# A change to a kernel

A Trainium2 kernel in raw Bass. Each change is traced through the code before it is run; then its result is given, and at the end why.

## The inputs

From the reference program:

~~~python
D_MODEL = 1024
BATCH = 1
SEQ = 512
DEPTH = 1
ATT_PATTERNS = ((128, 1), (512, 4), (2048, 16))
ATT_GROUPS = len(ATT_PATTERNS)
ATT_HEADS = 8
ATT_HEAD_DIM = 64
ATT_WIDTH = ATT_HEADS * ATT_HEAD_DIM
ATT_BLOCK = 128
RWKV_WIDTH = D_MODEL
RWKV_HEAD_DIM = 64
RWKV_HEADS = RWKV_WIDTH // RWKV_HEAD_DIM
DECAY_LORA = 64
AAA_LORA = 64
GATE_LORA = 160
D_FF = 2816
CONV_WIDTH = 3
N_BRANCHES = 2
ATT_IN = ATT_GROUPS * 3 * ATT_WIDTH
RWKV_IN = 3 * RWKV_WIDTH + DECAY_LORA + AAA_LORA + GATE_LORA
GATE_IN = N_BRANCHES * D_MODEL
N_IN = ATT_IN + RWKV_IN + GATE_IN
RMS_EPS = 1e-6
GN_EPS = 64e-5
CHUNK = 64
Q_BLOCK = 128
MLA_HEADS = 8
MLA_NOPE = 64
MLA_ROPE = 32
MLA_QK = MLA_NOPE + MLA_ROPE
MLA_V = 64
Q_LORA = 256
KV_LORA = 128
ROPE_BASE = 10000.0
CA_HEADS = 8
CA_HEAD_DIM = 64
LEFT_CHUNKS = 8
BAND = (LEFT_CHUNKS + 1) * CHUNK
MAX_REL = 256
MLA_WIDTH = MLA_HEADS * MLA_V
CA_WIDTH = CA_HEADS * CA_HEAD_DIM
N_GROUPS = 4
EXPERTS_PER_GROUP = 8
TOP_K = 2
EXPERT_FF = 256
def setup_inputs(seed=0):
    out = dict(first_inputs(seed))
    for name, value in second_inputs(seed + 1).items():
        if name != "x":
            out[name + "_2"] = value
    return out
def setup_inputs(seed=0):
    import zlib
    import numpy as np
    out = dict(_drawn_inputs(seed))
    spreads = {}
    factors = {'norm1_w': 2.967,
     'b_gate': 4.536,
     'w2': 7.34,
     'a0': 4.233,
     'k_k': 4.53,
     'k_a': 3.9,
     'lnx_w': 4.505,
     'lnx_b': 7.19,
     'conv_b': 3.769,
     'g_mix_2': 4.79,
     'g_q_2': 8.0,
     'g_kv_2': 8.0,
     'b_rg_2': 18.691,
     'b_re_2': 17.972,
     'g_final_2': 7.793,
     'g_ffn_2': 5.404}
    for name, (base, spread) in spreads.items():
        noise = np.random.default_rng([zlib.crc32(name.encode()), seed]).standard_normal(out[name].shape)
        drawn = base * np.exp(spread * noise) if base else spread * noise
        out[name] = __import__('jax').numpy.asarray(drawn.astype(out[name].dtype))
    for name, factor in factors.items():
        out[name] = (out[name] * factor).astype(out[name].dtype)
    return out
~~~

## The kernel

This version passes the check below. Parts that the changes do not touch are left out, as marked.

~~~python
from contextlib import ExitStack
import numpy as np
import concourse.bass as bass
from concourse import mybir
F32 = mybir.dt.float32
F32R = mybir.dt.float32r
I32 = mybir.dt.int32
ACT = mybir.ActivationFunctionType
ALU = mybir.AluOpType
AX = mybir.AxisListType
P = 128
T = 512
D = 1024
KT = D // P
R = 4
SLOT = 2048
# ... lines 17 to 24 left out
FF = 2816
FT = FF // P
# ... lines 27 to 34 left out
def shape_constants():
# ... lines 36 to 66 left out
    add("rows", np.broadcast_to(SLOTS * np.arange(32)[None, :], (P, 32)))
# ... lines 68 to 70 left out
PHASES = [("ada1", 24), ("lora", 2), ("rkv", 12), ("rw_out", 8), ("qk", 12), ("v", 6), ("at_out", 8), ("w_o", 4),
          ("up", 22), ("down", 12), ("ada2", 24), ("in2", 9), ("lat2", 14), ("mla_out", 8), ("band_out", 8),
          ("w_out2", 4), ("moe", 96)]
FIRST, _n = {}, 0
for _name, _k in PHASES:
    FIRST[_name] = _n
    _n += _k
STREAMED = (1, 0, 2)
# ... lines 79 to 102 left out
def build(nc, a, stop=99):
    with ExitStack() as ctx:
        offset_of = {}
        def sb(name, shape, dt=F32):
            offset_of[name] = -(-nc.sbuf_base // 32) * 32
# ... lines 108 to 110 left out
        ring = sb("ring", [P, R, SLOT])
# ... lines 112 to 116 left out
        arena = sb("arena", [P, 37888])
        ps = ctx.enter_context(nc.psum_tensor("ps", [P, 8, 512], F32))
        def area(at, *dims):
            n = int(np.prod(dims))
            v = arena[:, at:at + n]
            if len(dims) == 1:
                return v
            if len(dims) == 2:
                return v.rearrange("p (a b) -> p a b", b=dims[1])
            return v.rearrange("p (a b c) -> p a b c", b=dims[1], c=dims[2])
# ... lines 127 to 141 left out
        W2A2 = area(36352, D)
        G2 = area(20480, 2, D)
        ytmp = [[area(22528 + (s * 3 + i) * T, T) for i in range(3)] for s in range(2)]
        merged = area(30720, KT, T)
        gate = area(28416, 2, T)
        QK = area(0, 24, T)
        VT = area(12288, 4, 1536)
# ... lines 149 to 155 stand in the diff
            return nc.alloc_sbuf_tensor_at(name, [P, *shape], F32R, offset=at)
# ... lines 157 to 162 stand in the diff
        QA, KA = area(6656, 8, T), area(10752, 8, T)
        VA = area(14848, 4, T)
        QB, KB, VB = area(16896, 4, T), area(18944, 4, T), area(20992, 4, T)
        BT = area(23040, 8, T)
        CH = area(27136, T)
        COS, SIN = area(27648, T), area(28160, T)
        PROB2 = ([area(28672 + i * T, T) for i in range(2)], [area(at, T) for at in (29696, 36352)],
# ... lines 170 to 188 left out
        SEL, F1, F2 = [area(15136 + 128 * i_, 4, 32) for i_ in range(3)]
# ... lines 190 to 192 left out
        WGT, ROW0, RANK2, RANK_IN, WGT_IN = [area(15804 + 8 * i_, 8) for i_ in range(5)]
# ... lines 194 to 200 left out
        RSTD = sb("rstd", [P, T])[:, :]
        full = [sem(f"full{i}") for i in range(R)]
        half_done = sem("half_done")
        freed = {"A": sem("freed_by_act"), "D": sem("freed_by_dve")}
        act_link, dve_link, pool_link = sem("act_link"), sem("dve_link"), sem("pool_link")
# ... lines 206 to 216 left out
        y_added, centred, y_sq, y_root, y_final = [sem(n) for n in (
            "y_added", "centred", "y_squared", "y_rooted", "y_final")]
# ... lines 219 to 222 left out
        h_piece, h_high, w_high, w_low = [sem(n) for n in ("h_piece", "h_high_made", "weights_high_made", "weights_low_made")]
        convd, silud, hidd = sem("conv_scaled"), sem("silu_ready"), sem("hidden_ready")
# ... lines 225 to 238 left out
        HALVES = {"ada1": (0, 1), "lora": (0, 3), "rkv": (0, 24), "rw_out": (8, 8), "qk": (12, 12), "v": (6, 6),
                  "at_out": (8, 8), "w_o": (0, 8), "up": (0, 44), "down": (0, 8),
                  "ada2": (0, 1), "in2": (9, 8), "lat2": (14, 14), "mla_out": (8, 8), "band_out": (8, 8),
                  "w_out2": (0, 8), "moe": (0, 8)}
        BEFORE, na, nd = {}, 0, 0
        for ph, _k in PHASES:
            BEFORE[ph] = {"A": na, "D": nd}
            x_, y_ = HALVES.get(ph, (0, 0))
            na, nd = na + x_, nd + y_
        def full_value(m):
            up0, up1 = FIRST["up"], FIRST["up"] + 22
            ups = sum(1 for x in range(up0, min(m, up1 - 1) + 1) if x % R == m % R)
            return 16 * (m // R + 1 + ups)
        def drain_psum(pe, phase):
            for e in "AD":
                if BEFORE[phase][e]:
                    pe.wait_ge(freed[e], BEFORE[phase][e])
# ... lines 256 to 265 left out
        def parts1(unit, i):
# ... lines 267 to 270 left out
            for g in range(3):
# ... lines 272 to 276 left out
                vals += [VT[:, kt, g * T + h * 64:g * T + h * 64 + 64] for kt in range(lo // P, hi // P)]
            return {"scores": scores, "tiles": len(vals), "values": vals, "masks": maskl,
                    "out": slice(h * 64, h * 64 + 64), "scale": 0.125}
        def parts_mla(unit, i):
            qt, h = unit
            n_ = (qt + 1) * P
            return {"scores": [(0, [(QA[0:96, h, qt * P:n_], KA[0:96, h, 0:n_])], i % 2, n_)], "tiles": qt + 1,
                    "values": [VA[:, kt, h * 64:h * 64 + 64] for kt in range(qt + 1)],
                    "masks": [CH[:, 384 - qt * P:T]], "out": slice(h * 64, h * 64 + 64), "scale": 96 ** -0.5}
        def parts_band(unit, i):
            qt, h = unit
            n_, r = (qt + 1) * P, slice(h % 2 * 64, h % 2 * 64 + 64)
            return {"scores": [(0, [(QB[r, h // 2, qt * P:n_], KB[r, h // 2, 0:n_])], i % 2, n_)], "tiles": qt + 1,
                    "values": [VB[:, kt, h * 64:h * 64 + 64] for kt in range(qt + 1)],
                    "masks": [BT[:, h, 384 - qt * P:T]], "out": slice(h * 64, h * 64 + 64), "scale": 0.125}
        TURNED = []
        for parts_, us_ in ((parts1, units), (parts_mla, units), (parts_band, units)):
            for i_, u_ in enumerate(us_):
# ... lines 295 to 297 left out
        def _(sp):
            for src, dst in ((a["consts"][:, 0:CONST_AT["near"][0]], const[:]), (a["cols"], cols[:])):
                sp.dma_start(dst, src).then_inc(got_const, 16)
            xv = a["x"].rearrange("(k p) t -> p k t", p=P)
            n = [0]
            def load(src, parts=P):
                m = n[0]
                n[0] += 1
                if m >= R:
                    sp.wait_ge(half_done, 2 * (m - R) + 2)
                size = src.shape[1] * src.shape[2]
                dst = ring[0:parts, m % R, 0:size].rearrange("p (k c) -> p k c", c=src.shape[2])
                sp.dma_start(dst, src).then_inc(full[m % R], 16)
            def wcols(w, c0, nc_=256):
                return w.rearrange("(k p) c -> p k c", p=P)[:, :, c0:c0 + nc_]
            def stream(w, count, at=0, step=256):
                first = n[0]
                wv = w.rearrange("(k p) c -> p k c", p=P)
                with sp.Fori(0, count // R) as i:
                    for j in range(R):
                        m = first + j
                        sp.wait_ge(half_done, i * (2 * R) + (2 * (m - R) + 2))
                        sp.dma_start(ring[:, m % R, :].rearrange("p (k c) -> p k c", c=256),
                                     wv[:, :, bass.ds(i * (R * 256) + (at + j * 256), 256)]).then_inc(full[m % R], 16)
# ... lines 322 to 349 left out
            for g in range(3):
# ... lines 351 to 353 left out
                if g == 0:
                    sp.wait_ge(half_done, 2 * FIRST["qk"])
# ... lines 356 to 371 left out
            def up_load(m, j):
                for g in range(2):
                    dst = ring[:, m % R, :].rearrange("p (g k c) -> p g k c", g=2, c=P)[:, g]
                    sp.dma_start(dst, upv[:, g, :, j]).then_inc(full[m % R], 8 * 2)
            with sp.Fori(0, 5) as i:
                for j in range(R):
                    m = first + j
                    sp.wait_ge(half_done, i * (2 * R) + (2 * (m - R) + 2))
                    up_load(m, bass.ds(i * (R * P) + j * P, P))
            for j in range(20, 22):
                m = first + j
                sp.wait_ge(half_done, 2 * (m - R) + 2)
# ... lines 384 to 415 left out
            sp.wait_ge(half_done, 2 * first)
            sp.wait_ge(rounds_ready, 1)
            rounds = sp.value_load(NRD[0:1, 0:1].bitcast(I32), min_val=1, max_val=T // SLOTS)
            with sp.Fori(0, rounds) as r:
                with sp.Fori(0, 8) as i:
                    for j in range(4):
                        step = r * 32 + i * 4 + j
                        for part, w, c_ in ((0, gv, 256), (1, uv, 256), (2, wd, D)):
                            m = first + 3 * j + part
                            sp.wait_ge(*((down_made, step + 1), (gu_done, step * 2 + 1), (gu_done, step * 2 + 2))[part])
                            sp.dma_start(ring[:, m % R, :].rearrange("p (k c) -> p k c", c=c_),
                                         w[:, bass.ds(i * 4 + j, 1)].rearrange("p e k c -> p (e k) c")).then_inc(full[m % R], 16)
# ... lines 428 to 431 left out
        def _(pe):
            n = [0]
            def slot():
                m = n[0]
                n[0] += 1
                pe.wait_ge(full[m % R], full_value(m))
                return m
            def half(m, hf, bank, rhs, width=P, kts=KT, out=None, start=True, stop=True, inc=1, cols_=256, slot_=None):
                w = ring[:, m % R, 0:kts * cols_].rearrange("p (k c) -> p k c", c=cols_)
                dst = ps[0:width, bank, :] if out is None else out
                for k in range(kts):
                    mm = pe.matmul(dst, w[:, k, hf * P:hf * P + width], rhs(k),
                                   start=(start and k == 0), stop=(stop and k == kts - 1))
                mm.then_inc(half_done, inc)
            def wait_bank(phase, hh, who):
# ... lines 447 to 455 left out
            def ada(block_no, cvec):
# ... lines 457 to 461 left out
                def one_slot(i, s_):
                    m = first + s_
                    pe.wait_ge(full[m % R], i * 16 + full_value(m))
# ... lines 465 to 468 left out
                    mm.then_inc(half_done, 2)
# ... lines 470 to 530 left out
            for q in range(4):
# ... lines 532 to 539 left out
                def projected(m, hf, i):
                    hh = q * 6 + i
                    if hh >= 4:
                        pe.wait_ge(freed["D"], BEFORE["rkv"]["D"] + hh - 3)
# ... lines 544 to 559 left out
                pe.wait_ge(freed["D"], BEFORE["rkv"]["D"] + 6 * q + 6)
# ... lines 561 to 624 left out
            def y_state(j):
                if j >= 2:
                    pe.wait_ge(y_final, j - 1)
# ... lines 628 to 655 left out
            pe.wait_ge(y_final, 8)
            def gated_projection(phase, rhs, kts):
                drain_psum(pe, phase)
                for g in range(4):
                    m = slot()
                    for hf in range(2):
                        i = 2 * g + hf
                        if i >= 2:
                            pe.wait_ge(freed["A"], BEFORE[phase]["A"] + i - 1)
                        half(m, hf, i % 2, h_)
                    m = slot()
                    for hf in range(2):
                        i = 2 * g + hf
                        if i >= 2:
                            pe.wait_ge(freed["D"], BEFORE[phase]["D"] + i - 1)
                        half(m, hf, 2 + i % 2, rhs, kts=kts)
# ... lines 672 to 674 left out
            def alternate(phase, hh):
                if hh >= 4:
                    e = "AD"[hh % 2]
                    pe.wait_ge(freed[e], BEFORE[phase][e] + (hh - 4) // 2 + 1)
            drain_psum(pe, "qk")
            for t in range(12):
                m = slot()
                for hf in range(2):
                    alternate("qk", 2 * t + hf)
                    half(m, hf, (2 * t + hf) % 4, h_)
            def token_major(phase, count):
                drain_psum(pe, phase)
                for t in range(count):
                    m = slot()
                    w = ring[:, m % R, :].rearrange("p (k c) -> p k c", c=256)
                    for hf in range(2):
                        hh = 2 * t + hf
                        alternate(phase, hh)
                        for tt in range(2):
                            tok = (2 * hf + tt) * P
                            for k in range(KT):
                                mm = pe.matmul(ps[:, hh % 4, tt * 256:tt * 256 + 256], hT[:, k, tok:tok + P],
                                               w[:, k, :], start=(k == 0), stop=(k == KT - 1))
                        mm.then_inc(half_done, 1)
            token_major("v", 6)
            drain_psum(pe, "at_out")
            def attend(u0, us, parts_of, s_banks):
                def scores(i):
# ... lines 703 to 705 left out
                    for q_, ks, bk, n_ in parts_of(us[i], i)["scores"]:
                        for t_, (l, x) in enumerate(ks):
# ... lines 708 to 722 left out
                def weigh(i):
# ... lines 724 to 728 left out
                    for t_, v in enumerate(vs):
# ... lines 730 to 759 left out
            for t in range(4):
                m = slot()
                for hf in range(2):
                    hh = 2 * t + hf
                    if hh >= 4:
                        pe.wait_ge(freed["D"], BEFORE["w_o"]["D"] + hh - 3)
                    half(m, hf, hh % 4, lambda k: merged[:, k, :])
# ... lines 767 to 770 left out
            def up_slot(m, fv, hbase):
                pe.wait_ge(w_low, fv)
                for g in range(2):
                    wl, wh = [v.rearrange("p (g k c) -> p g k c", g=2, c=P)[:, g]
                              for v in (W_LOW[:, m % R, :], W_HIGH[:, (m - first) % 2, :])]
                    if hbase is not None:
                        pe.wait_ge(freed["D"], hbase + g)
                    for k in range(KT):
                        for i_, (w_, x_) in enumerate(((wl, H_HIGH), (wh, H_LOW), (wh, H_HIGH))):
                            mm = pe.matmul(ps[:, (2 * (m - first) + g) % 4, :], w_[:, k, :], x_[:, k, :],
                                           start=(k == 0 and i_ == 0), stop=(k == KT - 1 and i_ == 2))
                    mm.then_inc(half_done, 1)
            D0 = BEFORE["up"]["D"]
            for j in range(2):
                up_slot(first + j, j + 1, None)
            with pe.Fori(0, 5) as i:
                for j in range(2, 2 + R):
                    m = first + j
                    up_slot(m, i * R + (j + 1), i * (2 * R) + (D0 + 2 * j - 3))
            n[0] += 22
            pe.wait_ge(hidd, FT)
# ... lines 792 to 804 stand in the diff
            pe.wait_ge(silu_c, 1)
            drain_psum(pe, "ada2")
            ada(1, lambda k: C2S[:, k:k + 1])
            pe.wait_ge(normed, 4)
            drain_psum(pe, "in2")
            o = 0
            for t in range(7):
                m = slot()
                for hf in range(1 if t == 2 else 2):
                    alternate("in2", o)
                    half(m, hf, o % 4, h_, cols_=P if t == 2 else 256, inc=2 if t == 2 else 1)
                    o += 1
            def token_slots(phase, o, count, src, kts):
                for t in range(count):
                    m = slot()
                    w = ring[:, m % R, 0:kts * 256].rearrange("p (k c) -> p k c", c=256)
                    for hf in range(2):
                        alternate(phase, o)
                        for tt in range(2):
                            tok = (2 * hf + tt) * P
                            for k in range(kts):
                                mm = pe.matmul(ps[:, o % 4, tt * 256:tt * 256 + 256], src(k)[:, tok:tok + P],
                                               w[:, k, :], start=(k == 0), stop=(k == kts - 1))
                        mm.then_inc(half_done, 1)
# ... lines 829 to 837 left out
            for h in range(8):
                m = slot()
                for hf in range(2):
                    alternate("lat2", o)
                    half(m, hf, o % 4, lambda k: QL[:, k, :], width=96, kts=2)
                    o += 1
            for t in range(4):
                m = slot()
                for hf in range(2):
                    alternate("lat2", o)
                    w = ring[:, m % R, 0:P]
                    pe.matmul(ps[0:64, o % 4, :], w[:, hf * 64:hf * 64 + 64], KV, start=True, stop=True).then_inc(half_done, 1)
# ... lines 850 to 860 left out
            for t in range(4):
                m = slot()
                for hf in range(2):
                    hh = 2 * t + hf
                    if hh >= 4:
                        pe.wait_ge(freed["D"], BEFORE["w_out2"]["D"] + hh - 3)
                    half(m, hf, hh % 4, lambda k: merged2[:, k, :])
# ... lines 868 to 906 left out
            with pe.Fori(0, rounds) as r:
                with pe.Fori(0, 8) as i:
                    for j in range(4):
# ... lines 910 to 913 left out
                        for part in range(2):
                            m = first + 3 * j + part
                            pe.wait_ge(full[m % R], r * 384 + i * 48 + full_value(m))
                            w = ring[:, m % R, :].rearrange("p (k c) -> p k c", c=256)
                            for f in range(2):
                                for k in range(KT):
                                    mm = pe.matmul(ps[:, 2 + par, (2 * part + f) * SLOTS:(2 * part + f + 1) * SLOTS],
# ... lines 921 to 925 left out
                        pe.wait_ge(full[m % R], r * 384 + i * 48 + full_value(m))
# ... lines 927 to 929 left out
                        w = ring[:, m % R, :].rearrange("p (k c) -> p k c", c=D)
# ... lines 931 to 936 left out
            for k in range(KT):
                if k >= 2:
                    pe.wait_ge(freed["D"], BEFORE["moe"]["D"] + k - 1)
# ... lines 940 to 944 left out
        def _(act):
            lk = Link(act, act_link)
            act.wait_ge(got_const, 32)
            def norm_squares(k_norm, src):
                act.activation(hT, src, ACT.Square).then_inc(squared, 1)
            def norm_root(k_norm):
                act.wait_ge(summed, k_norm + 1)
                act.activation(RSTD, ps[:, 6, :], ACT.Sqrt, scale=1.0 / D, bias=EPSC).then_inc(rooted, 1)
            def copy_rows(phase, i, slots_):
                for s_ in slots_:
                    act.wait_ge(half_done, i * 8 + (2 * FIRST[phase] + 2 * s_ + 2))
                    act.activation(MROW[0:1, s_ % 4, :], ps[0:1, s_ % 4, 0:256], ACT.Copy).then_inc(row_copied, 1)
            def modulation_rows(phase, squares, root):
                copy_rows(phase, 0, range(2))
                with act.Fori(0, 2) as i:
                    copy_rows(phase, i, range(2, 6))
                squares()
                copy_rows(phase, 0, range(10, 14))
                root()
                with act.Fori(0, 2) as i:
                    copy_rows(phase, i, range(14, 18))
                copy_rows(phase, 0, range(22, 24))
            act.wait_ge(mod_ready, 1)
            act.activation(small[:, 5:6], ZERO, ACT.Copy).then_inc(row_copied, 2)
            def squares0():
                act.wait_ge(got_x, 16)
                norm_squares(0, x_in)
            modulation_rows("ada1", squares0, lambda: norm_root(0))
            if stop < 1:
                return
# ... lines 975 to 981 stand in the diff
            act.wait_ge(freed["D"], BEFORE["lora"]["D"] + 3)
            act.activation(GLO, GLO, ACT.Sigmoid).then_inc(act_link, 1)
            act.activation(GLO2[0:32], GLO2[0:32], ACT.Sigmoid).then_inc(act_link, 1)
            act.wait_ge(act_link, 3)
            act.activation(ZSINK, ZERO, ACT.Copy).then_inc(lora_ready, 1)
            np_ = len(PRODUCTS)
            def made_wait(q, name, s):
                act.wait_ge(made, 2 * np_ * q + 2 * PNAMES.index(name) + s + 1)
            def empty_half(q, name, s, dst):
                made_wait(q, name, s)
                act.activation(dst[0:64], ps[0:64, 4 + 2 * s, :], ACT.Copy).then_inc(emptA, 1)
            for q in range(4):
# ... lines 994 to 1002 left out
                def scale_own(i):
                    part, hf = STREAMED[i // 2], i % 2
                    act.wait_ge(half_done, 2 * FIRST["rkv"] + q * 6 + i + 1)
                    o = part * 8 + 2 * q + hf
                    act.activation(tmp[hf][part], ps[:, (q * 6 + i) % 4, :], ACT.Identity,
# ... lines 1008 to 1034 left out
                for s in range(2):
                    j = 2 * q + s
                    made_wait(q, "y0", s)
                    act.activation(Y0[0:64, j, :], ps[0:64, 4 + 2 * s, :], ACT.Copy).then_inc(emptA, 1)
                for s in range(2):
                    j = 2 * q + s
                    made_wait(q, "h", s)
                    act.activation(ST[0:64, :, j, :], chunks(ps[0:64, 4 + 2 * s, :]), ACT.Copy).then_inc(emptA, 1)
# ... lines 1043 to 1049 left out
            def y_roots(j):
                act.wait_ge(var_made, j + 1)
                if j >= 2:
                    act.wait_ge(y_final, j - 1)
# ... lines 1054 to 1059 left out
            def gates(phase, at):
                for g in range(4):
                    for hf in range(2):
                        i = 2 * g + hf
                        act.wait_ge(half_done, 2 * FIRST[phase] + 4 * g + hf + 1)
                        if i >= 2:
                            act.wait_ge(freed["D"], BEFORE[phase]["D"] + i - 1)
                        elif i == 0:
# ... lines 1068 to 1075 stand in the diff
            act.wait_ge(freed["D"], BEFORE["qk"]["D"])
            for i in range(12):
                act.wait_ge(half_done, 2 * FIRST["qk"] + 2 * i + 1)
                act.activation(QK[:, 2 * i, :], ps[:, 2 * i % 4, :], ACT.Copy).then_inc(freed["A"], 1)
            for i in range(6):
                act.wait_ge(half_done, 2 * FIRST["v"] + 2 * i + 1)
                act.activation(VT[:, 0:2, i * 256:i * 256 + 256], ps[:, 2 * i % 4, :].rearrange("p (a b) -> p a b", b=256),
                               ACT.Copy).then_inc(freed["A"], 1)
            turn_n = [0]
            def attend(u0, us, parts_of, prob, probT, OT):
# ... lines 1086 to 1091 left out
                def copies(i):
# ... lines 1093 to 1096 left out
                    for t_ in range(0, n_, 4):
# ... lines 1098 to 1101 left out
                        act.activation(probT[u % 2][:, t_ * P:(t_ + k) * P], ps[:, 4 + g % 2, 0:k * P], ACT.Copy).then_inc(turnedS, 1)
                def out_copy(i):
# ... lines 1104 to 1106 left out
                    act.activation(OT[:, :, qt * P:qt * P + P], ps[:, 3, :].rearrange("p (a b) -> p a b", b=P),
                                   ACT.Copy).then_inc(oready, 1)
# ... lines 1109 to 1119 left out
                return
            act.wait_ge(freed["D"], BEFORE["up"]["D"])
            act.wait_ge(half_done, 2 * FIRST["up"])
            norm_squares(1, xT)
            norm_root(1)
            up_first = FIRST["up"]
            def weights_high(j, i=0):
# ... lines 1127 to 1132 stand in the diff
                act.wait_ge(h_piece, k + 1)
                act.activation(H_HIGH[:, k, :], hT[:, k, :], ACT.Copy).then_inc(h_high, 1)
            act.wait_ge(normed, 2)
            H0 = 2 * FIRST["up"]
            D0 = BEFORE["up"]["D"]
            def up_scale(jj, hb, cb):
                for g in range(2):
                    act.wait_ge(half_done, hb(2 * jj + g + 1))
                    if jj >= 2:
                        act.wait_ge(hidd, cb(jj - 1))
                    act.activation(cvt[jj % 2][g], ps[:, (2 * jj + g) % 4, :], ACT.Identity,
                                   scale=up_col(2, g, jj, cb), bias=up_col(3, g, jj, cb)).then_inc(convd, 1)
            def up_silu(jj, hb, cb, db):
                act.wait_ge(freed["D"], db(2 * jj + 1))
                act.activation(sil[:, jj % 2, :], cvt[jj % 2][0], ACT.Silu).then_inc(silud, 1)
            def up_col(tap, g, jj, cb):
                base = (COL_AT["conv_w"] + tap * 44 if tap < 3 else COL_AT["conv_b"]) + g * FT
                i = cb(jj)
                return cols[:, base + i:base + i + 1] if isinstance(i, int) else cols[:, bass.ds(i + base, 1)]
            ident_ = (lambda v: H0 + v), (lambda v: v), (lambda v: D0 + v)
            for jj in range(2):
                up_scale(jj, ident_[0], ident_[1])
                weights_high(jj + 2)
                up_silu(jj, *ident_)
            with act.Fori(0, 4) as i:
                for jj in range(2, 2 + R):
                    f = (lambda v: i * 8 + (H0 + v)), (lambda v: i * 4 + v), (lambda v: i * 8 + (D0 + v))
                    up_scale(jj, f[0], f[1])
                    weights_high(jj + 2, i)
# ... lines 1162 to 1170 stand in the diff
            if stop < 5:
                return
            act.activation(C2S, col("c_2", 0, 8), ACT.Silu).then_inc(silu_c, 1)
            def squares3():
                act.wait_ge(normed, 3)
                norm_squares(3, xT)
            modulation_rows("ada2", squares3, lambda: norm_root(3))
            act.wait_ge(angled, 1)
            act.activation(ANG[:, 0:2, :], ANG[:, 0:2, :], ACT.Sin, bias=ZERO).then_inc(rotated, 1)
            def psum_out(phase, o, dst, src, v):
                act.wait_ge(half_done, 2 * FIRST[phase] + v)
                act.activation(dst, src, ACT.Copy).then_inc(freed["A"], 1)
# ... lines 1183 to 1191 left out
            act.wait_ge(freed["D"], BEFORE["in2"]["D"] + 1)
# ... lines 1193 to 1208 left out
            act.wait_ge(freed["D"], BEFORE["moe"]["D"])
            act.wait_ge(half_done, 2 * FIRST["moe"])
# ... lines 1211 to 1216 left out
            for g in range(8):
                act.wait_ge(h2_made, g + 1)
                act.activation(H2T[:, g // 2, g % 2 * 512:g % 2 * 512 + 512], ps[:, 4 + g % 2, :], ACT.Copy).then_inc(h2_ready, 1)
            for b in range(2):
                act.activation(SINK[:, b:b + 1], ZERO, ACT.Copy).then_inc(copied["A"], 1)
                act.activation(SINK[:, 2 + b:3 + b], ZERO, ACT.Copy).then_inc(y_stored[b], 16)
# ... lines 1223 to 1225 left out
            def tokens(value, par, hf):
                act.wait_ge(gathered, value)
                act.activation(XE[:, par, 4 * hf:4 * hf + 4].rearrange("p k s -> p (k s)"), ps[:, hf, :], ACT.Copy).then_inc(xe_ready, 1)
            tokens(1, 0, 0)
            tokens(2, 0, 1)
            with act.Fori(0, rounds) as r:
                with act.Fori(0, 8) as i:
                    for j in range(4):
# ... lines 1234 to 1240 left out
                        act.activation(YO[0:SLOTS, par, 0:512], ps[0:SLOTS, 4 + 2 * par, :], ACT.Copy).then_inc(copied["A"], 1)
                        act.wait_ge(copied["A"], step + 3)
                        act.wait_ge(copied["D"], step + 3)
                        act.dma_start(ybuf[:, bass.ds(i * 4 + j, 1), :].rearrange("t e d -> t (e d)"),
                                      YO[0:SLOTS, par, :]).then_inc(y_stored[par], 16)
                act.wait_ge(mixed, r * 4 + 4)
            act.wait_ge(freed["D"], BEFORE["moe"]["D"] + 8)
# ... lines 1248 to 1250 left out
        def _(pool):
# ... lines 1252 to 1254 left out
            for q in range(4):
                for li, b in enumerate(LEVELS):
                    for s in range(2):
                        dst = tmp[s][6 if li % 2 == 0 else 8]
# ... lines 1259 to 1263 left out
                        pool.tensor_tensor(chunks(dst), chunks(tmp[s][5]), rep(cst(f"level{b}"), NCH), ALU.mult).then_inc(maskp, 1)
            def weights_low(j, value):
                pool.wait_ge(w_high, value)
                slot_ = (FIRST["up"] + j) % R
                pool.tensor_tensor(W_LOW[:, slot_, :], ring[:, slot_, :], W_HIGH[:, j % 2, :].bitcast(F32), ALU.subtract).then_inc(w_low, 1)
            for j in range(2):
                weights_low(j, j + 1)
# ... lines 1271 to 1280 stand in the diff
            pool.wait_ge(bias_row, 16)
            pool.tensor_copy(BROW[0:8, 0:255], BROW[0:8, 255:256].broadcast_to([8, 255])).then_inc(pool_link, 1)
            pool.wait_ge(pool_link, 1)
            pool.dma_start(a["bias_scratch"], BROW[0:8, :].unsqueeze(1).broadcast_to([8, P, 640])).then_inc(bias_out, 16)
            pool.wait_ge(bias_out, 16)
            pool.dma_start(BT, bass.AP(a["bias_scratch"].tensor, 127, [[639, P], [P * 640, 8], [1, T]])).then_inc(got_bias, 16)
            if stop < 6:
                return
            pool.wait_ge(half_done, 2 * FIRST["w_out2"])
            pool.wait_ge(freed["D"], BEFORE["w_out2"]["D"])
# ... lines 1291 to 1296 left out
            with pool.Fori(0, rounds) as r:
# ... lines 1298 to 1301 left out
                for tt in range(4):
                    for w in range(2):
                        pool.indirect_dma_start(GY[:, 2 * tt + w, :], None, a["y_scratch"],
                                                bass.IndirectOffsetOnAxis(ap=IDX[:, 2 * tt + w:2 * tt + w + 1], axis=0)).then_inc(fetched[tt], 16)
                pool.wait_ge(round_held, r + 1)
        @block.vector
        def _(dve):
            lk = Link(dve, dve_link)
# ... lines 1310 to 1312 left out
            dve.memset(ZERO, 0.0).then_inc(dve_link, 1)
            lk.n += 1
            dve.wait_ge(dve_link, lk.n)
# ... lines 1316 to 1318 left out
            def modulation(phase, bias):
                dve.wait_ge(mod_turned, 1 if phase == "ada1" else 2)
# ... lines 1321 to 1324 left out
            def norm_scale(k_norm, src, dst):
                dve.wait_ge(rooted, k_norm + 1)
                lk.done(dve.reciprocal(RSTD, RSTD))
                lk.done(tt(dst, src, rep(RSTD, KT), ALU.mult))
            def norm_apply(k_norm, src, g, shift, dst, scaled_=False):
                if not scaled_:
                    norm_scale(k_norm, src, dst)
                for k in range(KT):
                    if shift is None:
                        ins = ts(dst[:, k, :], dst[:, k, :], g[:, k:k + 1], None, ALU.mult)
                    else:
                        ins = ts(dst[:, k, :], dst[:, k, :], g[:, k:k + 1], shift[:, k:k + 1], ALU.mult, ALU.add)
# ... lines 1337 to 1347 left out
            def shift(dst, bank, mu, rows=P):
# ... lines 1349 to 1351 left out
                stt(dst[0:rows, 1:T], ps[0:rows, bank, 0:T - 1], mu[0:rows], dst[0:rows, 1:T],
                    ALU.mult, ALU.add).then_inc(freed["D"], 1)
            for i, (dst, rows) in enumerate(((LOW, P), (GLO, P), (GLO2, 32))):
                shift(dst, i, col("mu", 24 + i), rows)
# ... lines 1356 to 1360 left out
            def empty_half(q, name, s, dst):
                made_wait(q, name, s)
                r, b = bank_rows(s, 1)
                dve.tensor_copy(dst[r], ps[r, b, :]).then_inc(emptD, 1)
            def empty_masked(q, name, s, dst, mask):
                made_wait(q, name, s)
                for e in range(2):
                    r, b = bank_rows(s, e)
                    ins = tt(chunks(dst[r]), chunks(ps[r, b, :]), rep(mask[r], NCH), ALU.mult)
                    if e == 0:
# ... lines 1371 to 1377 stand in the diff
                    ins = tt(dst[r], ps[r, b, :], src[r], ALU.add)
                    if e == 0:
                        lk(ins)
                    else:
                        ins.then_inc(emptD, 1)
            for q in range(4):
                def add_previous(i):
                    part, hf = STREAMED[i // 2], i % 2
                    shift(tmp[hf][part], (q * 6 + i) % 4, col("mu", part * 8 + 2 * q + hf))
                def complete(i):
                    dve.wait_ge(freed["D"], BEFORE["rkv"]["D"] + 6 * q + i)
                for s in range(2):
# ... lines 1390 to 1392 left out
                    tt(t_[6], t_[5], t_[3], ALU.subtract).then_inc(cum, 1)
# ... lines 1394 to 1450 left out
                for b in LEVELS:
                    for s in range(2):
                        empty_half(q, f"y{b}", s, tmp[s][4])
                    if b != LEVELS[-1]:
                        for s in range(2):
                            empty_added(q, f"x{b}", s, tmp[s][2], tmp[s][2])
                    for s in range(2):
                        empty_added(q, f"xT{b}", s, tmp[s][3], tmp[s][3])
# ... lines 1459 to 1461 left out
                for s in range(2):
                    empty_added(q, "r", s, RT[:, 2 * q + s, :], tmp[s][0])
                for s in range(2):
                    empty_half(q, "y0", s, Y0[:, 2 * q + s, :])
                for s in range(2):
# ... lines 1467 to 1469 left out
                    empty_added(q, "g", s, gt, gt)
# ... lines 1471 to 1500 left out
            def y_finish(j):
# ... lines 1502 to 1509 left out
                tt(y, ps[:, 4 + 2 * (j % 2), :], y, ALU.mult).then_inc(y_final, 1)
# ... lines 1511 to 1517 left out
            def gated(phase, first, gate, merged):
                for i in range(8):
                    g, hf = divmod(i, 2)
                    dve.wait_ge(half_done, 2 * FIRST[phase] + 4 * g + 2 + hf + 1)
                    dve.wait_ge(freed["A"], BEFORE[phase]["A"] + i + 1)
# ... lines 1523 to 1530 left out
            dve.wait_ge(freed["A"], BEFORE["qk"]["A"])
            for i in range(12):
                dve.wait_ge(half_done, 2 * FIRST["qk"] + 2 * i + 2)
                dve.tensor_copy(QK[:, 2 * i + 1, :], ps[:, (2 * i + 1) % 4, :]).then_inc(freed["D"], 1)
            for i in range(6):
                dve.wait_ge(half_done, 2 * FIRST["v"] + 2 * i + 2)
                dve.tensor_copy(VT[:, 2:4, i * 256:i * 256 + 256],
                                ps[:, (2 * i + 1) % 4, :].rearrange("p (a b) -> p a b", b=256)).then_inc(freed["D"], 1)
            def attend(u0, us, parts_of, prob, otok):
                def peaks(i):
# ... lines 1541 to 1546 left out
                    for g, (_, _, bk, n_) in enumerate(pt["scores"]):
# ... lines 1548 to 1556 left out
                    if len(pt["scores"]) > 1:
                        dve.wait_ge(dve_link, lk.n)
# ... lines 1559 to 1576 left out
                    if i >= 1:
                        outs(i - 1)
                    denominators(i)
                outs(len(us) - 1)
            dve.wait_ge(got_masks, 16)
            attend(0, units, parts1, PROB1[0], PROB1[2])
            gated("at_out", False, gate, merged)
# ... lines 1584 to 1590 stand in the diff
                    else:
                        dve.wait_ge(half_done, 2 * FIRST[phase] + i + 1)
                    stt(xT[:, i, :], ps[:, i % 4, :], mod[:, gcol + i:gcol + i + 1], xT[:, i, :],
                        ALU.mult, ALU.add).then_inc(freed["D"], 1)
            residual("w_o", 16)
            gain(1, col("norm2_w", 0, 8))
            norm_scale(1, xT, hT)
            for k in range(KT):
                ts(hT[:, k, :], hT[:, k, :], GAIN[:, k:k + 1], mod[:, 24 + k:25 + k], ALU.mult, ALU.add).then_inc(h_piece, 1)
            for k in range(KT):
                dve.wait_ge(h_high, k + 1)
                ins = tt(H_LOW[:, k, :], hT[:, k, :], H_HIGH[:, k, :].bitcast(F32), ALU.subtract)
            ins.then_inc(normed, 1)
            D0, H0 = BEFORE["up"]["D"], 2 * FIRST["up"]
            def up_slot(jj, cb, lbase):
                for g in range(2):
                    dst, bank = cvt[jj % 2][g], (2 * jj + g) % 4
                    dve.wait_ge(convd, 2 * cb(jj) + (g + 1) if isinstance(cb(jj), int) else cb(jj) * 2 + (g + 1))
                    stt(dst[:, 1:T], ps[:, bank, 0:T - 1], up_col(1, g, jj, cb), dst[:, 1:T], ALU.mult, ALU.add).then_inc(dve_link, 1)
                    dve.wait_ge(dve_link, lbase(g + 1))
                    stt(dst[:, 2:T], ps[:, bank, 0:T - 2], up_col(0, g, jj, cb), dst[:, 2:T], ALU.mult, ALU.add).then_inc(freed["D"], 1)
# ... lines 1612 to 1630 stand in the diff
                return
            norm_scale(3, xT, hT)
            modulation("ada2", col("b_ada_2", 0, 48))
            gain(0, col("g_mix_2", 0, 8))
            ts(ONE, ZERO, 1.0, None, ALU.add).then_inc(freed["D"], 1)
            norm_apply(3, xT, GAIN, mod[:, 0:8], hT, scaled_=True)
            dve.wait_ge(got_pos, 32)
# ... lines 1638 to 1644 left out
            for i_, quarter in enumerate((0.0, 0.25)):
                o_, tr = ANG[:, i_, :], ANG[:, 3, :]
# ... lines 1647 to 1653 left out
                if i_ == 0:
# ... lines 1655 to 1665 left out
            def psum_out(phase, dst, src, v):
                dve.wait_ge(half_done, 2 * FIRST[phase] + v)
                dve.tensor_copy(dst, src).then_inc(freed["D"], 1)
# ... lines 1669 to 1680 left out
            dve.wait_ge(freed["A"], BEFORE["in2"]["A"] + 3)
            dve.wait_ge(freed["D"], BEFORE["in2"]["D"] + 2)
# ... lines 1683 to 1686 left out
            for h in range(8):
                dve.wait_ge(half_done, 2 * FIRST["lat2"] + 2 * h + 2)
                tt(ROT[r, h % 2, :], ps[r, (2 * h + 1) % 4, :], SIN[r], ALU.mult).then_inc(freed["D"], 1)
                dve.wait_ge(freed["A"], BEFORE["lat2"]["A"] + h + 1)
                dve.wait_ge(freed["D"], BEFORE["lat2"]["D"] + h + 1)
# ... lines 1692 to 1703 left out
            residual("w_out2", 16)
# ... lines 1705 to 1712 left out
            red = lambda o_, i_, op: lk.done(dve.tensor_reduce(o_, i_, AX.X, op))
            rank = lambda k: cst("rank")[:, 0:k].unsqueeze(1).broadcast_to([P, 4, k])
            GM, M1, M2, MX, GS = [rt_[0][:, 4 * i:4 * i + 4] for i in range(5)]
            def first_max(dst, scratch, x, mx, k):
# ... lines 1717 to 1719 left out
                lk.done(tt(dst, scratch, bc(MX, k), ALU.is_equal))
# ... lines 1721 to 1735 left out
            lk.done(tt(ex[:, :, 0:4], LG, bc(GM, 4), ALU.subtract))
            tt(ex[:, :, 4], M2, M1, ALU.subtract).then_inc(route_exp, 1)
# ... lines 1738 to 1807 left out
                        dve.tensor_copy(YO[0:SLOTS, par, 512:D], ps[0:SLOTS, 5 + 2 * par, :]).then_inc(copied["D"], 1)
# ... lines 1809 to 1823 left out
            dve.reciprocal(RSTD, RSTD).then_inc(tail_link, 1)
            dve.wait_ge(tail_link, 1)
            tt(hT, xT, rep(RSTD, KT), ALU.mult).then_inc(tail_link, 1)
# ... lines 1827 to 1876 left out
~~~

## The check

Each version is built for the chip and then run in the instruction-level simulator with its race detector on. The run must end, and the outputs must be finite and agree with the reference within bounds. A version can fail by a data race, a semaphore race, a deadlock, NaN or inf, wrong values, a read of memory that it has not written, or a refusal by the build. The simulator fills memory that was never written with NaN and refuses most reads of bytes that still belong to an earlier tile. The race detector takes semaphore waits and drains, with what follows from them, as order. Queue order serves between TensorE's matmuls and transposes, except in the row-tile case below; on another engine it does not order a compute instruction's write after an earlier compute instruction's read, whatever the distance. It also counts as data races, when nothing orders them, two engines on one PSUM bank and 32-partition quadrant, reads included; two matmuls from different row tiles of one tiling mode into one bank and quadrant; and two Pool instructions in which different Q7 cores both read or both write the same 16 partitions, the cores being counted from each operand's start partition. A wait on an engine's compute instruction covers its earlier compute instructions. Most reads of SBUF or PSUM bytes last written under another tensor's name are refused, padding included.

## Change 1, to the kernel above

~~~diff
--- before.py
+++ after.py
@@ -149,7 +149,6 @@
         masks = area(18432, 1792)
         near, every4, every16 = masks[:, 0:256], masks[:, 256:768], masks[:, 768:1280]
         xT = area(0, KT, T)
-        hid = area(4096, FT, T)
         cvt = [[area(16384 + (s * 2 + i) * T, T) for i in range(2)] for s in range(2)]
         sil = area(18432, 2, T)
         def rounded(name, at, *shape):
@@ -157,6 +156,9 @@
         H_HIGH = rounded("h_high", offset_of["arena"] + 19456 * 4, KT, T)
         H_LOW = rounded("h_low", offset_of["hT"], KT, T)
         W_HIGH = rounded("w_high", offset_of["arena"] + 23552 * 4, 2, SLOT)
+        HID_HIGH = rounded("hid_high", offset_of["arena"] + 4096 * 4, FT, T)
+        HID_LOW = (rounded("hid_low_first", offset_of["arena"] + 15360 * 4, 2, T),
+                   rounded("hid_low_rest", offset_of["arena"] + 27648 * 4, FT - 2, T))
         W_LOW = rounded("w_low", offset_of["ring"], R, SLOT)
         QL, KV = area(4096, 2, T), area(5120, T)
         KR, KRS = area(5632, T), area(6144, T)
@@ -792,13 +794,22 @@
             drain_psum(pe, "down")
             for mm_ in range(4):
                 for part, kts in enumerate((8, 8, 6)):
-                    m = slot()
+                    m = n[0]
+                    n[0] += 1
+                    d = m - FIRST["down"]
+                    pe.wait_ge(w_low, 22 + d + 1)
+                    wl, wh = [v[:, 0:kts * 256].rearrange("p (k c) -> p k c", c=256) for v in (W_LOW[:, m % R, :], W_HIGH[:, d % 2, :])]
                     for hf in range(2):
                         hh = 2 * mm_ + hf
                         if hh >= 4 and part == 0:
                             pe.wait_ge(freed["D"], BEFORE["down"]["D"] + hh - 3)
-                        half(m, hf, hh % 4, lambda k, part=part: hid[:, part * 8 + k, :], kts=kts,
-                             start=(part == 0), stop=(part == 2))
+                        for k in range(kts):
+                            kt = part * 8 + k
+                            x_low = HID_LOW[0][:, kt, :] if kt < 2 else HID_LOW[1][:, kt - 2, :]
+                            for i_, (w_, x_) in enumerate(((wl, HID_HIGH[:, kt, :]), (wh, x_low), (wh, HID_HIGH[:, kt, :]))):
+                                mm = pe.matmul(ps[:, hh % 4, :], w_[:, k, hf * P:hf * P + P], x_,
+                                               start=(kt == 0 and i_ == 0), stop=(kt == FT - 1 and i_ == 2))
+                        mm.then_inc(half_done, 1)
             norm_sum(2)
             if stop < 5:
                 return
@@ -975,7 +986,7 @@
             act.wait_ge(got_lora, 32)
             for i, (dst, rows) in enumerate(((LOW, P), (GLO, P), (GLO2, 32))):
                 act.wait_ge(half_done, 2 * FIRST["lora"] + (1, 2, 4)[i])
-                act.activation(dst[0:rows], ps[0:rows, i, :], ACT.Copy if False else ACT.Identity,
+                act.activation(dst[0:rows], ps[0:rows, i, :], ACT.Identity,
                                scale=OMU[0:rows, 24 + i:25 + i], bias=ZERO[0:rows]).then_inc(scaled, 1)
             act.wait_ge(freed["D"], BEFORE["lora"]["D"] + 1)
             act.activation(LOW[0:64], LOW[0:64], ACT.Tanh).then_inc(act_link, 1)
@@ -1068,8 +1079,7 @@
                             act.wait_ge(freed["D"], BEFORE[phase]["D"])
                         gb, bias = (gate, col("b_gate", at + i)) if at is not None else (gate2, ZERO)
                         act.activation(gb[:, i % 2, :], ps[:, i % 2, :], ACT.Sigmoid, bias=bias).then_inc(freed["A"], 1)
-            if True:
-                act.wait_ge(y_final, 8)
+            act.wait_ge(y_final, 8)
             gates("rw_out", 8)
             if stop < 3:
                 return
@@ -1127,6 +1137,12 @@
                 m = up_first + j
                 act.wait_ge(full[m % R], full_value(m) + 32 * i)
                 act.activation(W_HIGH[:, j % 2, :], ring[:, m % R, :], ACT.Copy).then_inc(w_high, 1)
+            def down_weights_high(d):
+                m = FIRST["down"] + d
+                size = (2048, 2048, 1536)[d % 3]
+                act.wait_ge(full[m % R], full_value(m))
+                act.wait_ge(half_done, 2 * (m - 2) + 2)
+                act.activation(W_HIGH[:, d % 2, 0:size], ring[:, m % R, 0:size], ACT.Copy).then_inc(w_high, 1)
             weights_high(0)
             weights_high(1)
             for k in range(KT):
@@ -1162,9 +1178,10 @@
                     up_silu(jj, *f)
             for jj in range(18, 22):
                 up_scale(jj, ident_[0], ident_[1])
-                if jj < 20:
-                    weights_high(jj + 2)
+                weights_high(jj + 2) if jj < 20 else down_weights_high(jj - 20)
                 up_silu(jj, *ident_)
+            for d in range(2, 12):
+                down_weights_high(d)
             act.wait_ge(freed["D"], BEFORE["ada2"]["D"])
             norm_squares(2, xT)
             norm_root(2)
@@ -1271,10 +1288,15 @@
             with pool.Fori(0, 5) as i:
                 for j in range(2, 2 + R):
                     weights_low(j, i * R + (j + 1))
+            for d in range(12):
+                slot_, size = (FIRST["down"] + d) % R, (2048, 2048, 1536)[d % 3]
+                pool.wait_ge(w_high, 22 + d + 1)
+                pool.tensor_tensor(W_LOW[:, slot_, 0:size], ring[:, slot_, 0:size], W_HIGH[:, d % 2, 0:size].bitcast(F32),
+                                   ALU.subtract).then_inc(w_low, 1)
             if stop < 5:
                 return
-            pool.wait_ge(half_done, 2 * FIRST["down"])
-            pool.wait_ge(freed["D"], BEFORE["down"]["D"])
+            pool.wait_ge(half_done, 2 * FIRST["ada2"])
+            pool.wait_ge(freed["D"], BEFORE["ada2"]["D"])
             pool.dma_start(BROW[0:8, 255:640], a["rel_reversed"][:, 0:385]).then_inc(bias_row, 16)
             pool.dma_start(CH, a["consts"][:, CONST_AT["chunked"][0]:CONST_AT["chunked"][0] + T]).then_inc(got_pos, 16)
             pool.dma_start(ANG[:, 3, :].bitcast(I32), a["positions"].partition_broadcast(P)).then_inc(got_pos, 16)
@@ -1371,7 +1393,7 @@
                         lk(ins)
                     else:
                         ins.then_inc(emptD, 1)
-            def empty_added(q, name, s, dst, src, out3=None):
+            def empty_added(q, name, s, dst, src):
                 made_wait(q, name, s)
                 for e in range(2):
                     r, b = bank_rows(s, e)
@@ -1584,7 +1606,7 @@
             if stop < 4:
                 return
             dve.wait_ge(got_x1, 16)
-            def residual(phase, gcol, wait_to=None):
+            def residual(phase, gcol):
                 for i in range(8):
                     if phase == "down":
                         dve.wait_ge(half_done, 2 * FIRST[phase] + 6 * (i // 2) + 4 + i % 2 + 1)
@@ -1612,19 +1634,26 @@
                 dve.wait_ge(silud, cb(jj) + 1)
                 dve.wait_ge(freed["D"], (cb(jj) * 2) + (D0 + 2))
                 i = cb(jj)
-                h_out = hid[:, i, :] if isinstance(i, int) else hid[:, bass.ds(i, 1), :].rearrange("p a t -> p (a t)")
-                tt(h_out, sil[:, jj % 2, :], cvt[jj % 2][1], ALU.mult).then_inc(hidd, 1)
+                val = cvt[jj % 2][1]
+                plain = area(4096, FT, T)
+                high, read, low = ((HID_HIGH[:, i, :], plain[:, i, :], HID_LOW[0][:, i, :]) if isinstance(i, int) else
+                             [v.rearrange("p a t -> p (a t)") for v in (HID_HIGH[:, bass.ds(i, 1), :], plain[:, bass.ds(i, 1), :], HID_LOW[1][:, bass.ds(i - 2, 1), :])])
+                tt(val, sil[:, jj % 2, :], val, ALU.mult).then_inc(dve_link, 1)
+                dve.wait_ge(dve_link, lbase(3))
+                dve.tensor_copy(high, val).then_inc(dve_link, 1)
+                dve.wait_ge(dve_link, lbase(4))
+                tt(low, val, read, ALU.subtract).then_inc(hidd, 1)
             def up_col(tap, g, jj, cb):
                 base = COL_AT["conv_w"] + tap * 44 + g * FT
                 i = cb(jj)
                 return cols[:, base + i:base + i + 1] if isinstance(i, int) else cols[:, bass.ds(i + base, 1)]
             l0 = lk.n
             for jj in range(2):
-                up_slot(jj, lambda v: v, lambda v: l0 + 2 * jj + v)
+                up_slot(jj, lambda v: v, lambda v: l0 + 4 * jj + v)
             with dve.Fori(0, 5) as i:
                 for jj in range(2, 2 + R):
-                    up_slot(jj, lambda v: i * 4 + v, lambda v: i * 8 + (l0 + 2 * jj + v))
-            lk.n = l0 + 44
+                    up_slot(jj, lambda v: i * 4 + v, lambda v: i * 16 + (l0 + 4 * jj + v))
+            lk.n = l0 + 88
             residual("down", 40)
             norm_apply(2, xT, col("norm_f_w", 0, 8), None, xT)
             if stop < 5:
~~~

### Trace

1. The hunks in order.
 - Hunks 1 and 2 remove `hid`. They add `HID_HIGH` at arena word 4096 (FT,T), and `HID_LOW` in two tensors: word 15360 (2,T) and word 27648 (20,T).
 - Hunk 3: PE in "down" waits `w_low` and runs three products per k from `W_LOW`/`W_HIGH`.
 - Hunks 4 and 5 simplify a conditional expression and an `if True`.
 - Hunk 6 adds `down_weights_high` on ACT (`full`, `half_done`, `w_high`). Hunk 7 calls it twice among the last up slots and ten times after them.
 - Hunk 8: Pool makes twelve more `W_LOW` pieces, and its bias and position DMAs now wait for "ada2" counts.
 - Hunks 9 and 10 drop unused parameters.
 - Hunk 11: DVE forms the product in place, copies it to `HID_HIGH`, and subtracts a read through `plain = area(4096, FT, T)` into `HID_LOW`. Link counts go from 2 to 4 per slot.

2. Space. `HID_HIGH` covers words 4096 to 4096+22*512=15360. `hid_low_first` covers 15360 to 16384, where `cvt` begins. `hid_low_rest` covers 27648 to 27648+10240=37888, exactly the arena's end. `cvt` is 16384 to 18432, `sil` up to 19456, `H_HIGH` up to 23552, `W_HIGH` up to 27648. All are disjoint, and no SBUF is added.

3. Are the old contents of the new low region still in use? `gate` (28416 to 29440) and `merged` (30720 to 34816) lie in it. `merged` is last read by the w_o matmuls. The first write to `hid_low_rest` is at jj=2, after `convd` waits that follow from `half_done` of up slots, which PE issues after w_o. `gate` is read before `merged` is complete. `VT` ended at 18432 and covered 15360, but its attention readers precede w_o too. Nothing is in use.

4. `w_high` count. Two calls up front give slots 0 and 1; jj=0,1 give 2 and 3; four trips of jj=2..5 give 4 to 19; jj=18,19 give 20 and 21. That is 22. Down piece d is number 23+d, and Pool waits `22 + d + 1`. `w_low` is 2+20=22 beforehand, and PE waits `22 + d + 1`. The numbers match for d=0, for d=5 (28) and for d=11 (34).

5. Can ACT overwrite a `W_HIGH` half still being read? For d=0, `act.wait_ge(half_done, 2 * (m - 2) + 2)` covers up slot 20, which used half 0. PE's use of slot m-2 itself followed Pool's `w_low` for it, so Pool's read is covered as well. For d=2 the wait covers down slot 0, and d=11 waits for d=9. For Pool, the wait on `w_high` carries ACT's `full` wait, so the ring bytes have landed. The SP load shown waits for both halves of slot m-R. The down loading lines are left out.

6. Is there a cycle? At jj=20 ACT has passed `up_scale(20)`, so up slot 20 is already complete and `down_weights_high(0)` proceeds. At jj=21 the same holds for slot 21; after that `up_silu(21)` runs. d=2 needs PE to finish down slot 0, which needs `hidd`=22, the drained banks and `w_low`=23. DVE produces `hidd` after `up_silu(21)`, and Pool has 23 after ACT's d=0. Down slot 6 (hh=4) needs a residual step, which waits `half_done` at 6*0+4+0+1=5 in the phase, reached by slot 2. No cycle closes.

7. PE operands. Piece sizes are 8*256=2048, 2048 and 6*256=1536, matching the high and low slices. kt runs 0..21; `start` is at kt=0 with i_=0 and `stop` at kt=21 with i_=2. Bank hh%4 holds one group at a time. Each hf increments `half_done` once, as `half` did. The sum is low*high + high*low + high*high, which is the intended split.

8. DVE link counts. Per slot, g=0 gives 1 and g=1 gives 2, the product gives 3 and the copy gives 4. The bases are l0+4*jj, then i*16+l0+4*jj. jj=0 waits l0+1..l0+4; jj=1 waits l0+5..l0+8; jj=2 with i=0 waits l0+9; jj=5 with i=4 ends at l0+64+20+4=l0+88. `lk.n = l0 + 88` agrees. The product waits `silud` and `freed["D"]`, so both convolution results are complete. The copy waits for the product and the subtraction waits for the copy, so the order on the queue is backed by waits. ACT's next write to `cvt` waits `hidd`, now on the last instruction. Low index `i - 2` gives 0 at jj=2 and 19 at slot 21, in bounds.

9. Under which name is each new read made? At jj=0, `dve.tensor_copy(high, val)` writes `HID_HIGH[:, 0, :]`, tensor "hid_high", words 4096 to 4608. The next instruction is `tt(low, val, read, ALU.subtract)` with `read = plain[:, 0, :]`, and `plain = area(4096, FT, T)` is a slice of `arena`. The bytes are the same, but the last writer used the name "hid_high" and the reader uses "arena". The check refuses most reads of bytes last written under another tensor's name.

10. Does something bring the bytes back under the arena name, or do unchanged lines make such a read? Between copy and subtraction there is only `dve.wait_ge(dve_link, lbase(4))`. The parallel lines read through the writer's own name: `H_HIGH[:, k, :].bitcast(F32)` and `W_HIGH[:, j % 2, :].bitcast(F32)`. `W_LOW` is written after `ring` is read and is then read as `W_LOW`. So no line closes this one, and it happens on every schedule at the first up slot, again in the loop through `plain[:, bass.ds(i, 1), :]`.

11. Remaining places. Pool's later DMAs into `CH`, `BT` and `ANG` touch words that `hid_low_rest` and `W_HIGH` held; `half_done` at `2 * FIRST["ada2"]` puts them after all down matmuls, and they write before anything reads. The other edits do not change the instructions. The new fp32r outputs come from DVE, ACT and Pool operations on SBUF, like those for `H_LOW`, `H_HIGH` and `W_LOW`.

12. Weighing. Counts, order, space and arithmetic all close. The one fault is the read of hid_high's bytes as `arena` in the first `up_slot`, certain on every schedule and met before the down phase. The forecast is a refused read of bytes belonging to another tensor.

Verdict before the run: it reads memory that it has not written, or goes out of bounds (chance of passing: 6 in 100).

### Result

The version read memory that it had not written, or went out of bounds.

~~~text
RuntimeError: Attempt to read data for sbuf tensor arena (id: 12) accessed memory that's potentially conflicting with
  - hid_high_52 (line 155, 
~~~

## Trying a fix

Step 9 found it. The message's `arena` (id: 12) is the name behind `plain`, and `hid_high_52` is the writer's tensor, made at line 155, the `return` of `rounded`. The text is cut after that. The repair must read through `HID_HIGH` itself; bitcasting before slicing covers both branches.

~~~diff
--- before.py
+++ after.py
@@ -1636,5 +1636,5 @@
                 i = cb(jj)
                 val = cvt[jj % 2][1]
-                plain = area(4096, FT, T)
+                plain = HID_HIGH[:, :, :].bitcast(F32)
                 high, read, low = ((HID_HIGH[:, i, :], plain[:, i, :], HID_LOW[0][:, i, :]) if isinstance(i, int) else
                              [v.rearrange("p a t -> p (a t)") for v in (HID_HIGH[:, bass.ds(i, 1), :], plain[:, bass.ds(i, 1), :], HID_LOW[1][:, bass.ds(i - 2, 1), :])])
~~~

Both `plain[:, i, :]` and the `bass.ds` form now read the bytes under the name that wrote them, as the `H_HIGH` and `W_HIGH` subtractions already do. No address, count or wait changes, and the trace's sums hold. The remaining risks are slicing a three-dimensional bitcast view with a loop value, and a fault in the down phase or a left-out line that the first refusal hid. Both look small. Chance of passing: 86 in 100.

The patched version was refused by the build.

~~~text
DOES NOT COMPILE: (TensorTensor: I-14784)Source Kernel "kernel:"File "kernel.py",line 1645 [INTERNAL_ERROR] [NCC_IBIR228] State buffer allocation failed: total size of tensors that need to be allocated in state buffer to execute I-14784 exceeds state buffer per-partition capacity.
Total accessed bytes per partition: 237576
Tensor details:
arena: 151552 Bytes per Partition and total of: 19398656 Bytes in SB
hid_high_52: 45056 Bytes per Partition and total of: 5767168 Bytes in SB
hid_low_rest_54: 40960 Bytes per Partition and total of: 5242880 Bytes in SB
SB partition size: 229376
[cut]
~~~

### A second try, on top of the first

The first try's cause stands: the read under the name `arena` is no longer reported, and a limit it had no occasion to meet now shows. Line 1645 is `tt(low, val, read, ALU.subtract)`. In the loop it names `arena` (151552 bytes), `hid_high_52` (45056) and `hid_low_rest_54` (40960). They sum to 237568; the message counts 237576, above 229376. The build adds whole tensors per instruction, though these overlap. Reading through `plain` had left only `arena` and the low tensor, 192512; the bitcast added the third. Splitting two pieces off `HID_HIGH` would still leave 233472. The repair can spread the names over two instructions: subtract in place in `val` (196608), then copy `val` to `low` (192512). Each slot then makes five link increments, four before the last instruction plus one for the in-place difference.

~~~diff
--- before.py
+++ after.py
@@ -1643,5 +1643,7 @@
                 dve.tensor_copy(high, val).then_inc(dve_link, 1)
                 dve.wait_ge(dve_link, lbase(4))
-                tt(low, val, read, ALU.subtract).then_inc(hidd, 1)
+                tt(val, val, read, ALU.subtract).then_inc(dve_link, 1)
+                dve.wait_ge(dve_link, lbase(5))
+                dve.tensor_copy(low, val).then_inc(hidd, 1)
             def up_col(tap, g, jj, cb):
                 base = COL_AT["conv_w"] + tap * 44 + g * FT
@@ -1650,9 +1652,9 @@
             l0 = lk.n
             for jj in range(2):
-                up_slot(jj, lambda v: v, lambda v: l0 + 4 * jj + v)
+                up_slot(jj, lambda v: v, lambda v: l0 + 5 * jj + v)
             with dve.Fori(0, 5) as i:
                 for jj in range(2, 2 + R):
-                    up_slot(jj, lambda v: i * 4 + v, lambda v: i * 16 + (l0 + 4 * jj + v))
-            lk.n = l0 + 88
+                    up_slot(jj, lambda v: i * 4 + v, lambda v: i * 20 + (l0 + 5 * jj + v))
+            lk.n = l0 + 110
             residual("down", 40)
             norm_apply(2, xT, col("norm_f_w", 0, 8), None, xT)
~~~

No loop instruction now names more than `arena` and one hidden tensor, the same pair as the existing copy to `high`. The wait on `lbase(4)` orders that copy before `val` is overwritten, and `lbase(5)` orders the final copy. `hidd` stays last, so ACT and PE still wait for everything. The counts end at l0+80+25+5=l0+110. The remaining risks are one more register expression in the loop and a fault the build refusal hid. Chance of passing: 85 in 100.

The patched version passed the check.

The run confirms that both faults are gone and that the bitcast view can be sliced with a loop value; no chip ran it. The program subtracts the same bits as before, so the bitcast only quiets the name rule, while the in-place split meets the build's size limit. It costs one more DVE instruction and wait per slot. The first try's build was refused before the simulator ran, so the missing report under the name `arena` showed nothing then; the passing run bears that cause out. The pair named in the second try is only that of the in-place subtraction: in the loop, the final copy names `arena` and `hid_low_rest`, while the copy to `high` names `arena` and `hid_high`.

## Why change 1 failed

The check's text decides the first fault: most reads of bytes last written under another tensor's name are refused. Order is not at issue, since `dve.wait_ge(dve_link, lbase(4))` already stood between writer and reader. Before the change `hid` was a slice of `arena`, written and read as such, and the rounded tensors were read back through their own names.

The second rule comes from the build's message: the tensors that one instruction accesses may not add up to more than a partition holds, here with each counted whole although they lie over one another. The old product instruction named `arena` alone, so it could not meet that limit.

By the code, a chip would read the same bytes through either name after the copy's wait, so only the checker objects to the alias; the failing version on a chip is not run.

The trace in hindsight. The forecast was right, by the right cause. Steps 9 and 10 decided it and hold. Step 11 leaves out that `BT`, words 23040 to 27136, also covers the end of `H_HIGH`. `BT` and `CH`, words 27136 to 27648, stop before `hid_low_rest`, so what the step says of that tensor rests on `ANG`, whose place is left out. The counts 22, 34 and `l0 + 88` recount correctly for the version traced; the patched version needs `l0 + 110`. Step 5 rested partly on the left-out down loads. The patched version's pass supports the trace's findings on counts, cycles and space in the simulator. The size limit came up only with the first try, whose forecast did not foresee it.

To carry over. When two tensors lie over the same bytes, check that each read goes through the tensor that last wrote them, with a bitcast where another dtype is needed; a semaphore wait does not satisfy the check's name rule. Then add up the whole tensors that each instruction names, since overlapping ones can count in full against the partition.
